# A change to a kernel

A Trainium2 kernel in Tile. Each change is traced through the code before it is run; then its result is given, and at the end why.

## The inputs

From the reference program:

~~~python
D_MODEL = 1024
BATCH = 1
SEQ = 256
DEPTH = 2
M_MLSTM = 512
MLSTM_HEADS = 4
MLSTM_HEAD_DIM = M_MLSTM // MLSTM_HEADS
CHUNK = 128
CONV_WIDTH = 5
FORGET_BIAS_LO = 3.0
FORGET_BIAS_HI = 6.0
M_FOURIER = 256
FOURIER_GROUPS = 4
FOURIER_GROUP_DIM = M_FOURIER // FOURIER_GROUPS
M_S5 = 256
S5_GROUP = 16
S5_GROUPS = M_S5 // S5_GROUP
S5_STATE = 64
DT_MIN = 1e-3
DT_MAX = 1e-1
N_BRANCHES = 3
D_FF = 4 * D_MODEL
EPS = 1e-6
OFF_Q = 0
OFF_K = OFF_Q + M_MLSTM
OFF_V = OFF_K + M_MLSTM
OFF_O = OFF_V + M_MLSTM
OFF_IG = OFF_O + M_MLSTM
OFF_FG = OFF_IG + 2 * MLSTM_HEADS
OFF_FOURIER = OFF_FG + 2 * MLSTM_HEADS
OFF_S5 = OFF_FOURIER + M_FOURIER
OFF_GATE = OFF_S5 + M_S5
N_IN = OFF_GATE + N_BRANCHES * D_MODEL
kernel_name = 'hybrid_mlstm_fnet_s5_encoder'
F32 = jnp.float32
~~~

## The kernel

This version passes the check below. Parts that the changes do not touch are left out, as marked.

~~~python
import math
from contextlib import ExitStack
import numpy as np
import concourse.bass as bass
import concourse.tile as tile
from concourse import mybir
from concourse._compat import with_exitstack
F32 = mybir.dt.float32
F32R = mybir.dt.float32r
AF = mybir.ActivationFunctionType
ALU = mybir.AluOpType
P = 128
D = 1024
S = 256
NT = S // P
DEPTH = 2
NK = D // P
NH = 4
DH = 128
M_ML = NH * DH
M_FO = 256
# ... lines 22 to 27 left out
D_FF = 4 * D
EPS = 1e-6
OFF_Q = 0
OFF_V = 2 * M_ML
OFF_O = OFF_V + M_ML
OFF_IG = OFF_O + M_ML
OFF_FG = OFF_IG + 2 * NH
OFF_FO = OFF_FG + 2 * NH
OFF_S5 = OFF_FO + M_FO
OFF_GATE = OFF_S5 + M_S5
N_IN = OFF_GATE + 3 * D
NIGF = OFF_S5 - OFF_IG
JN = S // 2
CW = 5
# ... lines 42 to 46 left out
INV_2PI = 1.0 / (2.0 * math.pi)
# ... lines 48 to 53 stand in the diff
C_M2 = C_JT + JN
# ... lines 55 to 57 left out
NCST = C_HP + 2
def shape_constants():
# ... lines 60 to 65 left out
    same = (p[:, None] // FO_DIM) == (p[None, :] // FO_DIM)
# ... lines 67 to 80 left out
    c[:, C_M8] = p < NH
    c[:, C_M8 + 1] = p >= NH
    c[:, C_HP] = math.pi / 2
# ... lines 84 to 90 stand in the diff
    ROFF[_n] = _o
# ... lines 92 to 94 left out
def encoder_kernel(ctx: ExitStack, tc: tile.TileContext, a: dict, out: bass.AP, dbg=None):
# ... lines 96 to 99 left out
    wp = ctx.enter_context(tc.tile_pool(name="wp", bufs=3))
    bp = ctx.enter_context(tc.tile_pool(name="bp", bufs=7))
    tp = ctx.enter_context(tc.tile_pool(name="tp", bufs=8))
    sp = ctx.enter_context(tc.tile_pool(name="sp", bufs=2))
    mmp = ctx.enter_context(tc.tile_pool(name="mmp", bufs=4, space=PSUM))
    accp = ctx.enter_context(tc.tile_pool(name="accp", bufs=4, space=PSUM))
    dp = ctx.enter_context(tc.tile_pool(name="dp", bufs=2, space=DRAM))
    uid = [0]
    def nm(s):
        uid[0] += 1
        return f"{s}_{uid[0]}"
    def mm_ps():
        return mmp.tile([P, 512], F32, tag="mm", name=nm("mm"))
    def acc_ps():
        return accp.tile([P, 512], F32, tag="acc", name=nm("acc"))
    def ring(shape, dt=F32):
        return bp.tile(shape, dt, tag="ring", name=nm("ring"))
    def t1k(shape=None, dt=F32):
        return tp.tile(shape or [P, S], dt, tag="t1k", name=nm("t1k"))
    def small(shape, tag, bufs=2):
        return sp.tile(shape, F32, tag=tag, name=nm(tag), bufs=bufs)
    def per(shape, name, dt=F32):
        return cp.tile(shape, dt, tag=name, name=name)
    act = nc.scalar.activation
    V = nc.vector
    G = nc.gpsimd
    stt = V.scalar_tensor_tensor
    mm = nc.tensor.matmul
    def dump(name, ap):
        if dbg is not None and name in dbg:
            nc.sync.dma_start(dbg[name], ap)
    x_sb = per([P, NT, D], "x_sb")
    xin = a["x"]
    for t in range(NT):
        nc.sync.dma_start(x_sb[:, t, :], xin[0, t * P:(t + 1) * P, :])
    cst = per([P, NCST], "cst")
    nc.scalar.dma_start(cst, a["cst"])
# ... lines 137 to 142 stand in the diff
    QT = per([P, 2, 2, 2, 2, P], "QT")
    Wt = per([P, 2, 2, 2 * NGP, 2, GC], "Wt")
    Kbd = per([P, 2, 2, 4, 32], "Kbd")
    tabC = per([P, 2 * NGP, JN], "tabC")
    tabS = per([P, 2 * NGP, JN], "tabS")
# ... lines 148 to 170 stand in the diff
            for c in range(2):
# ... lines 172 to 189 stand in the diff
        V.tensor_scalar(k, xin, 1.0 / math.log(2.0), MAGIC, ALU.mult, ALU.add)
        V.tensor_scalar(k, k, MAGIC, None, ALU.subtract)
        stt(r, k, -LN2_1, xin, ALU.mult, ALU.add)
# ... lines 193 to 201 left out
    def log1p_cols(o, e, shape, tag):
# ... lines 203 to 209 left out
        for n in (11, 9, 7, 5, 3):
# ... lines 211 to 251 stand in the diff
            nc.scalar.dma_start(rows[o:o + n, :], src)
        b = a["b_in"]
        put("s5b", b[l, OFF_S5:OFF_GATE].rearrange("(r c) -> r c", c=P))
        put("qkb", b[l, OFF_Q:OFF_V].rearrange("(r c) -> r c", c=P))
        put("ob", b[l, OFF_O:OFF_IG].rearrange("(r c) -> r c", c=P))
        put("gb", b[l, OFF_GATE:N_IN].rearrange("(r c) -> r c", c=P))
# ... lines 258 to 265 stand in the diff
        transpose(ps[:, :NROW], rows[:NROW, :], NROW)
        c = per([P, NROW], f"pc{l}")
        V.tensor_copy(c, ps[:, :NROW])
        ch = per([P, NROW], f"pch{l}")
        V.tensor_scalar(ch, c, 0.5, None, ALU.mult)
        pc.append(c)
        pch.append(ch)
    def col(l, name, i=0, n=1, half=False):
        t = pch[l] if half else pc[l]
        return t[:, ROFF[name] + i:ROFF[name] + i + n]
    def s5_rows():
# ... lines 277 to 287 left out
        nc.scalar.dma_start(lim, a["s5_lam_im"].rearrange("l d (gp g) p -> (l d gp) (g p)", g=2))
# ... lines 289 to 294 stand in the diff
        dtb = dt.unsqueeze(2).broadcast_to([R, 2, NST])
        V.tensor_tensor(b3(X), b3(lre), dtb, ALU.mult)
        V.tensor_tensor(b3(th), b3(lim), dtb, ALU.mult)
        tn = rt("tn")
        act(tn, X, AF.Tanh, scale=0.5)
# ... lines 300 to 303 left out
        stt(E, tn, 2.0, om, ALU.mult, ALU.mult)
# ... lines 305 to 310 stand in the diff
        stt(r, kk, -TWO_PI_3, r, ALU.mult, ALU.add)
        V.tensor_scalar(r, r, SIN_MAX, -SIN_MAX, ALU.min, ALU.max)
        s1 = rt("s1")
        sh = rt("sh")
        act(s1, r, AF.Sin)
        act(sh, r, AF.Sin, scale=0.5)
# ... lines 317 to 322 left out
        stt(lm1, cm1, 1.0, E, ALU.add, ALU.mult)
        V.tensor_add(lm1, lm1, cm1)
        V.tensor_scalar(stk[:, 2, :], lm1, 1.0, None, ALU.add)
# ... lines 326 to 331 stand in the diff
        V.tensor_mul(d2, lim, lim)
# ... lines 333 to 335 left out
        n2 = rt("n2")
# ... lines 337 to 342 left out
        V.tensor_sub(n1, n1, n2)
        V.tensor_mul(stk[:, 1, :], n1, den)
        ps = acc_ps()
# ... lines 346 to 351 stand in the diff
        wb = pcol(5).unsqueeze(2).broadcast_to([P, W16, JN])
        jb = cst[:, C_JT:C_JT + JN].unsqueeze(1).broadcast_to([P, W16, JN])
        G.tensor_tensor(tabC, wb, jb, ALU.mult)
        V.tensor_scalar(tabS, tabC, MAGIC, None, ALU.add)
        V.tensor_scalar(tabS, tabS, MAGIC, None, ALU.subtract)
        G.tensor_tensor(tabC, tabC, tabS, ALU.subtract)
# ... lines 358 to 363 stand in the diff
        tm = buf[:, 1536:2048].rearrange("p (r g c) -> p r g c", r=2, c=GC)
        for i, n in enumerate(("s5_b_re", "s5_b_im")):
            nc.sync.dma_start(braw[:, i], a[n][l].rearrange("d (gp g) p c -> (g p) (d gp) c", g=2))
        def cmul(ore, oim, ar, ai, br, bi, t1, t2, conj=False):
# ... lines 368 to 372 left out
            G.tensor_tensor(oim, t1, t2, ALU.subtract if conj else ALU.add)
        def bc(i):
# ... lines 375 to 380 stand in the diff
            for t in range(2):
                G.tensor_tensor(Qbd[:, r, t], bb[:, r, t].unsqueeze(2).broadcast_to([P, W16, 2, GC]), m2, ALU.mult)
        for r in range(2):
            for t in range(2):
                ps = acc_ps()
# ... lines 386 to 391 stand in the diff
            for dup in range(2):
                nc.sync.dma_start(crow[:, i, :, dup, :], src)
        for r in range(2):
            ps = acc_ps()
            for q in range(4):
# ... lines 397 to 408 stand in the diff
                for r in range(2):
                    for g4 in range(4):
                        g = d * NGP + ct * 4 + g4
# ... lines 412 to 414 left out
        V.tensor_tensor(Kbd.rearrange("p d c g k -> p (d c) g k"),
                        kp[:, :P].rearrange("p (q k) -> p q k", k=32).unsqueeze(2).broadcast_to([P, 4, 4, 32]),
                        cst[:, C_M4:C_M4 + 4].unsqueeze(1).unsqueeze(3).broadcast_to([P, 4, 4, 32]), ALU.mult)
        for d in range(2):
# ... lines 419 to 431 stand in the diff
                    for tau in range(2):
# ... lines 433 to 439 stand in the diff
                            elif d == 0:
                                mm(bp4[g4][:, o + 1:o + JN], w, zsT[rows, ct, 1, 0:JN - 1], start=False, stop=True,
                                   skip_group_check=True)
# ... lines 443 to 475 stand in the diff
            for e in range(2):
                mm(yv[:, ct, e, :], Kbd[:, 1 - e, ct].rearrange("p g k -> p (g k)"), zsT[:, ct, e, :],
                   start=(ct == 0 and e == 0), stop=False, skip_group_check=True)
        for d in range(2):
            for ct in range(2):
                for e in range(2):
                    for r in range(2):
                        for g4 in range(4):
# ... lines 484 to 492 stand in the diff
            act(q, y, AF.Square)
# ... lines 494 to 497 left out
            stt(g, q, 1.0, y, ALU.add, ALU.mult)
            ej = lambda t: t.rearrange("p (e j) -> p e j", e=2)
# ... lines 500 to 550 stand in the diff
        act(ab, fgv, AF.Abs)
# ... lines 552 to 561 stand in the diff
        kw = dict(skip_group_check=True)
        mm(cps[:, 0:4], le, nl[:, 0, 0:4], start=True, stop=True, **kw)
# ... lines 564 to 570 left out
        r8 = small([P, NT, 8], "r8", 1)
# ... lines 572 to 577 left out
        M8 = sp.tile([8, S], F32, tag="M8", name=nm("M8"), bufs=1)
        Mf = sp.tile([8, S], F32, tag="Mf", name=nm("Mf"), bufs=1)
# ... lines 580 to 590 stand in the diff
        for t in range(NT):
            transpose(cps2[:, t * 8:t * 8 + 8], M8[:, t * P:(t + 1) * P], 8)
# ... lines 593 to 599 stand in the diff
                go = gi if t == d else Gx[d]
# ... lines 601 to 640 stand in the diff
            for jt in range(NT):
                mm(sps[jt][:, :S], qk[:, NH + h, jt * P:(jt + 1) * P], qk[:, h, :], start=True, stop=True)
            pt = {}
            for d in range(2):
                for jt in range(NT):
# ... lines 646 to 655 stand in the diff
                    js = [j for j in range(NT) if (j <= t if d == 0 else j >= t)]
                    for i, j in enumerate(js):
# ... lines 658 to 662 left out
                V.tensor_tensor(rd, rd, em[:, t].rearrange("p (d h) -> p d h", d=2)[:, :, h], ALU.max)
                V.reciprocal(rd, rd)
# ... lines 665 to 673 stand in the diff
        for t in range(NT):
            for h in range(NH):
# ... lines 676 to 692 stand in the diff
                transpose(ps[:, t * P:(t + 1) * P], hm[:, t, h, :])
            og = t1k()
# ... lines 695 to 706 stand in the diff
            hi, lo = wo[k]
# ... lines 708 to 727 stand in the diff
                        k == 0, k == 1)
                for i, pp in ((1, p2), (0, p1)):
                    for k in range(2):
                        o = i * 2 * P + c * P
                        mm3(pp[:, :S], gu[0][:, k, o:o + P], gu[1][:, k, o:o + P], yg[0][:, k, :], yg[1][:, k, :],
# ... lines 733 to 739 stand in the diff
                act(s2, p2[:, :S], AF.Tanh, scale=0.5, bias=col(l, "bg", 8 + n, half=True))
                z1 = t1k()
# ... lines 742 to 745 left out
                m_ = t1k()
                stt(m_, th3[0][:, n, :], 1.0, pm[:, :S], ALU.add, ALU.mult)
# ... lines 748 to 815 stand in the diff
def kernel(**inputs):
# ... lines 817 to 819 left out
    arrays, aps = {}, {}
    host = {n: np.ascontiguousarray(inputs[n]) for n in _INS}
    host["cst"] = shape_constants()
    for n, v in host.items():
# ... lines 824 to 830 stand in the diff
~~~

## The check

Each version is built for the chip and then run in the instruction-level simulator with its race detector on. The run must end, and the outputs must be finite and agree with the reference within bounds. A version can fail by a data race, a semaphore race, a deadlock, NaN or inf, wrong values, a read of memory that it has not written, or a refusal by the build. The simulator fills memory that was never written with NaN and refuses most reads of bytes that still belong to an earlier tile. Tile gives a tile its slot at its first write; tiles of one tag take their slots in the order in which the code first writes them, while other ready work may be reordered; a deadlock over slots is found when the kernel is built. The race detector takes semaphore waits and drains, with what follows from them, as order. Queue order serves between TensorE's matmuls and transposes, except in the row-tile case below; on another engine it does not order a compute instruction's write after an earlier compute instruction's read, whatever the distance. It also counts as data races, when nothing orders them, two engines on one PSUM bank and 32-partition quadrant, reads included; two matmuls from different row tiles of one tiling mode into one bank and quadrant; and two Pool instructions in which different Q7 cores both read or both write the same 16 partitions, the cores being counted from each operand's start partition. A wait on an engine's compute instruction covers its earlier compute instructions. Most reads of SBUF or PSUM bytes last written under another tensor's name are refused, padding included.

## Change 1, to the kernel above

~~~diff
--- before.py
+++ after.py
@@ -48,6 +48,7 @@
 MAGIC = 12582912.0
 SIN_MAX = 3.1415925
 SIN_TURN = 6.2831850
+ROOT_D = math.sqrt(D)
 GELU_C = math.sqrt(2.0 / math.pi)
 C_ID, C_LE, C_GE, C_CD, C_SD, C_CS = 0, 128, 256, 384, 512, 640
 C_JT = C_CS + 2 * 2 * S
@@ -84,7 +85,7 @@
     c[:, C_HP + 1] = -0.5
     return c.astype(np.float32)
 ROWS = [("s5b", 2), ("qkb", 8), ("ob", 4), ("gb", 24), ("cw", 40), ("cb", 8), ("ng", 4),
-        ("gm", 8), ("gf", 8), ("bg", 16), ("sd", 2)]
+        ("bg", 16), ("sd", 2)]
 ROFF = {}
 _o = 0
 for _n, _c in ROWS:
@@ -137,6 +138,7 @@
     ident = cst[:, C_ID:C_ID + P]
     ones = per([P, P], "ones")
     G.memset(ones, 1.0)
+    junk = per([P, 512], "junk", mybir.dt.bfloat16)
     hT = [per([P, NK, S], f"hT{i}", F32R) for i in range(2)]
     v_sb = per([P, NT, NH, DH + 1], "v_sb")
     G.memset(v_sb[:, :, :, DH:DH + 1], 1.0)
@@ -148,23 +150,37 @@
     par = per([P, 6, 32], "par")
     def transpose(o, i, k=P):
         nc.tensor.transpose(o, i, cst[:k, C_ID:C_ID + k])
-    def wunit(pieces, shape):
+    def wunit(pieces, shape, in_ring=False):
         raw = wp.tile(shape, F32, tag="raw", name=nm("raw"))
-        hi = wp.tile(shape, F32R, tag="whi", name=nm("whi"))
-        lo = wp.tile(shape, F32R, tag="wlo", name=nm("wlo"))
+        if in_ring:
+            both = ring([P, 2] + shape[1:], F32R)
+            hi, lo = both[:, 0], both[:, 1]
+        else:
+            hi = wp.tile(shape, F32R, tag="whi", name=nm("whi"))
+            lo = wp.tile(shape, F32R, tag="wlo", name=nm("wlo"))
         for dst, src in pieces:
             nc.sync.dma_start(dst(raw), src)
         act(hi, raw, AF.Copy)
         V.tensor_sub(lo, raw, hi.bitcast(F32))
         return hi, lo
-    def wcols(w, k0, kn, c0, cn):
+    def wcols(w, k0, kn, c0, cn, in_ring=False):
         return wunit([(lambda r: r, w[k0 * P:(k0 + kn) * P, c0:c0 + cn].rearrange("(k p) c -> p k c", p=P))],
-                     [P, kn, cn])
+                     [P, kn, cn], in_ring)
     def mm3(o, lhi, llo, rhi, rlo, start, stop):
         mm(o, lhi, rhi, start=start, stop=False)
         mm(o, lhi, rlo, start=False, stop=False)
         mm(o, llo, rhi, start=False, stop=stop)
-    def wstat_pair(w, c0, nk, ahi, alo, kper=4):
+    side = []
+    def tick(budget):
+        while side and budget > 0:
+            try:
+                budget -= next(side[0])
+            except StopIteration:
+                side.pop(0)
+    def flush():
+        while side:
+            tick(1e9)
+    def wstat_pair(w, c0, nk, ahi, alo, kper=4, budget=0.0):
         ps = [mm_ps() for _ in range(2)]
         for k0 in range(0, nk, kper):
             hi, lo = wcols(w, k0, kper, c0, 2 * P)
@@ -172,18 +188,57 @@
                 for k in range(kper):
                     mm3(ps[c][:, :S], hi[:, k, c * P:(c + 1) * P], lo[:, k, c * P:(c + 1) * P],
                         ahi[:, k0 + k, :], alo[:, k0 + k, :], k0 + k == 0, k0 + k == nk - 1)
+            tick(budget)
         return ps
-    def rstd_of(ss, n):
-        if n == 2:
-            s1 = small([P, 1], "rs1")
-            G.tensor_tensor(s1, ss[:, 0:1], ss[:, 1:2], ALU.add)
-        else:
-            s1 = ss[:, 0:1]
-        s2 = small([P, 1], "rs2")
-        G.tensor_scalar(s2, s1, 1.0 / D, EPS, ALU.mult, ALU.add)
-        s3 = small([P, 1], "rs3")
+    def rstd_of(ss):
+        s2 = small([P, 1], "rs2", 4)
+        G.tensor_scalar(s2, ss[:, 0:1], ss[:, 1:2], D * EPS, ALU.add, ALU.add)
+        s3 = small([P, 1], "rs3", 4)
         G.tensor_tensor(s3, s2, cst[:, C_HP + 1:C_HP + 2], ALU.pow)
         return s3
+    def half(c):
+        return slice(c * 512, (c + 1) * 512)
+    def w2k():
+        return sp.tile([P, 512], F32, tag="w2k", name=nm("w2k"), bufs=4)
+    def prenorm(t, g):
+        ss = small([P, 2], "ss", 4)
+        for c in range(2):
+            act(junk, x_sb[:, t, half(c)], AF.Square, accum_out=ss[:, c:c + 1])
+        rs = rstd_of(ss)
+        for c in range(2):
+            h = w2k()
+            stt(h, x_sb[:, t, half(c)], rs, g[:, half(c)], ALU.mult, ALU.mult)
+            ps = acc_ps()
+            for k in range(4):
+                transpose(ps[:, k * P:(k + 1) * P], h[:, k * P:(k + 1) * P])
+            o = [hT[i][:, c * 4:(c + 1) * 4, t * P:(t + 1) * P] for i in range(2)]
+            p3 = ps.rearrange("p (k q) -> p k q", k=4)
+            act(o[0], p3, AF.Copy, scale=ROOT_D)
+            stt(o[1], p3, ROOT_D, o[0].bitcast(F32), ALU.mult, ALU.subtract)
+    def postnorm(t, ps, g, store=False):
+        ss = small([P, 2], "ss", 4)
+        fg = []
+        for c in range(2):
+            act(junk, ps[c], AF.Square, accum_out=ss[:, c:c + 1])
+            f = w2k()
+            stt(f, ps[c], ROOT_D, g[:, half(c)], ALU.mult, ALU.mult)
+            fg.append(f)
+        rs = rstd_of(ss)
+        for c in range(2):
+            xv = x_sb[:, t, half(c)]
+            stt(xv, fg[c], rs, xv, ALU.mult, ALU.add)
+            if store:
+                nc.sync.dma_start(out[0, t * P:(t + 1) * P, half(c)], xv)
+    def load_gains(gpre, gpost):
+        gg = ring([P, 2, D])
+        for i, src in enumerate((gpre, gpost)):
+            if src is not None:
+                nc.sync.dma_start(gg[:, i, :], src.partition_broadcast(P))
+        return gg
+    def bcast_load(tag, src, n):
+        tl = sp.tile([P, n], F32, tag=tag, name=nm(tag), bufs=1)
+        nc.sync.dma_start(tl, src.partition_broadcast(P))
+        return tl
     def exp_cols(o, xin, shape, tag):
         k, r, p = (small(shape, f"{tag}{i}", 1) for i in range(3))
         ki = sp.tile(shape, mybir.dt.int32, tag=f"{tag}i", name=nm("ki"), bufs=1)
@@ -211,41 +266,9 @@
             stt(p, p, 1.0 / n, q, ALU.add, ALU.mult)
         V.tensor_scalar(p, p, 2.0, 2.0, ALU.mult, ALU.add)
         V.tensor_mul(o, p, s)
-    def prenorm(t, gcol):
-        ss = small([P, 2], "ss")
-        for c in range(2):
-            junk = sp.tile([P, 512], F32, tag="w2k", name=nm("junk"), bufs=3)
-            act(junk, x_sb[:, t, c * 512:(c + 1) * 512], AF.Square, accum_out=ss[:, c:c + 1])
-        rs = rstd_of(ss, 2)
-        for c in range(2):
-            h = sp.tile([P, 512], F32, tag="w2k", name=nm("hn"), bufs=3)
-            V.tensor_scalar(h, x_sb[:, t, c * 512:(c + 1) * 512], rs, None, ALU.mult)
-            ps = acc_ps()
-            for k in range(4):
-                transpose(ps[:, k * P:(k + 1) * P], h[:, k * P:(k + 1) * P])
-            for k in range(4):
-                kk = c * 4 + k
-                g = gcol[:, kk:kk + 1]
-                act(hT[0][:, kk, t * P:(t + 1) * P], ps[:, k * P:(k + 1) * P], AF.Copy, scale=g)
-                stt(hT[1][:, kk, t * P:(t + 1) * P], ps[:, k * P:(k + 1) * P], g,
-                    hT[0][:, kk, t * P:(t + 1) * P].bitcast(F32), ALU.mult, ALU.subtract)
-    def postnorm(t, ps, gbc):
-        ss = small([P, 2], "ss")
-        for c in range(2):
-            junk = sp.tile([P, 512], F32, tag="w2k", name=nm("junk"), bufs=3)
-            act(junk, ps[c], AF.Square, accum_out=ss[:, c:c + 1])
-        rs = rstd_of(ss, 2)
-        for c in range(2):
-            y = sp.tile([P, 512], F32, tag="w2k", name=nm("pn"), bufs=3)
-            stt(y, ps[c], rs, gbc[:, c * 512:(c + 1) * 512], ALU.mult, ALU.mult)
-            V.tensor_add(x_sb[:, t, c * 512:(c + 1) * 512], x_sb[:, t, c * 512:(c + 1) * 512], y)
-    def bcast_load(tag, src, n):
-        tl = sp.tile([P, n], F32, tag=tag, name=nm(tag), bufs=1)
-        nc.sync.dma_start(tl, src.partition_broadcast(P))
-        return tl
     pc, pch = [], []
     def load_columns(l):
-        rows = sp.tile([P, P], F32, tag="prow", name=nm("prow"), bufs=1)
+        rows = w2k()[:, 0:P]
         def put(name, src):
             o = ROFF[name]
             n = dict(ROWS)[name]
@@ -258,8 +281,6 @@
         put("cw", a["conv_w"][l].rearrange("w (r c) -> (w r) c", c=P))
         put("cb", a["conv_b"][l].rearrange("(r c) -> r c", c=P))
         put("ng", a["mlstm_norm_g"][l].rearrange("(r c) -> r c", c=P))
-        put("gm", a["g_mix_pre"][l].rearrange("(r c) -> r c", c=P))
-        put("gf", a["g_ffn_pre"][l].rearrange("(r c) -> r c", c=P))
         put("bg", a["b_glu"][l].rearrange("(r c) -> r c", c=P))
         put("sd", a["s5_d"][l].rearrange("g c -> (g c)").rearrange("(r c) -> r c", c=P))
         ps = acc_ps()
@@ -289,6 +310,7 @@
         nc.scalar.dma_start(ld, a["s5_log_dt"].rearrange("l d (gp g) -> (l d gp) g", g=2))
         dt = rt("dt", 2)
         exp_cols(dt, ld, [R, 2], "ex")
+        yield 3.0
         X = rt("X")
         th = rt("th")
         b3 = lambda t: t.rearrange("r (g p) -> r g p", g=2)
@@ -305,6 +327,7 @@
         kk = rt("kk")
         V.tensor_scalar(kk, th, INV_2PI, MAGIC, ALU.mult, ALU.add)
         V.tensor_scalar(kk, kk, MAGIC, None, ALU.subtract)
+        yield 1.0
         r = rt("r")
         stt(r, kk, -TWO_PI_1, th, ALU.mult, ALU.add)
         stt(r, kk, -TWO_PI_2, r, ALU.mult, ALU.add)
@@ -326,6 +349,7 @@
         V.tensor_mul(stk[:, 3, :], mag, s1)
         V.tensor_mul(stk[:, 4, :], mag, mag)
         V.tensor_scalar(stk[:, 5, :], r, INV_2PI, None, ALU.mult)
+        yield 1.5
         den = rt("den")
         d2 = rt("d2")
         V.tensor_mul(den, lre, lre)
@@ -346,6 +370,7 @@
         for i in range(6):
             transpose(ps[:, i * R:(i + 1) * R], stk[:, i, :], R)
         V.tensor_copy(par, ps[:, :6 * R])
+        yield 1.5
     def s5_tables(l):
         W16 = 2 * NGP
         pcol = lambda i: par[:, i, l * W16:(l + 1) * W16]
@@ -358,6 +383,7 @@
         act(tabS, tabC, AF.Sin, scale=SIN_TURN)
         act(tabC, tabC, AF.Abs)
         act(tabC, tabC, AF.Sin, scale=-SIN_TURN, bias=cst[:, C_HP:C_HP + 1])
+        yield 2.0
         buf = ring([P, 2048])
         braw = buf[:, 0:512].rearrange("p (r g c) -> p r g c", r=2, c=GC)
         bb = buf[:, 512:1536].rearrange("p (r t g c) -> p r t g c", r=2, t=2, c=GC)
@@ -375,6 +401,7 @@
             return pcol(i).unsqueeze(2).broadcast_to([P, W16, GC])
         cmul(bb[:, 0, 0], bb[:, 1, 0], bc(0), bc(1), braw[:, 0], braw[:, 1], tm[:, 0], tm[:, 1])
         cmul(bb[:, 0, 1], bb[:, 1, 1], bc(2), bc(3), bb[:, 0, 0], bb[:, 1, 0], tm[:, 0], tm[:, 1])
+        yield 0.5
         Qbd = ring([P, 2, 2, W16, 2, GC])
         m2 = cst[:, C_M2:C_M2 + 2].unsqueeze(1).unsqueeze(3).broadcast_to([P, W16, 2, GC])
         for r in range(2):
@@ -386,6 +413,7 @@
                 for q in range(4):
                     transpose(ps[:, q * P:(q + 1) * P], Qbd[:, r, t, q * 4:(q + 1) * 4])
                 act(QT[:, r, t], ps, AF.Copy)
+        yield 0.5
         crow = ring([P, 2, 4, 2, NST])
         for i, n in enumerate(("s5_c_re", "s5_c_im")):
             src = a[n][l].rearrange("d g c p -> (d g c) p").rearrange("(q r) p -> r q p", r=P)
@@ -397,12 +425,14 @@
                 transpose(ps[:, q * P:(q + 1) * P], crow[:, r, q])
             mk = cst[:, C_M2 + 2 * r:C_M2 + 2 * r + 2].unsqueeze(1).unsqueeze(3).broadcast_to([P, W16, 2, GC])
             V.tensor_tensor(Wt[:, r, 0], ps.rearrange("p (g h c) -> p g h c", h=2, c=GC), mk, ALU.mult)
+        yield 1.0
         tw = ring([P, 2, W16, 32])
         f3 = lambda t: t.rearrange("p g h c -> p g (h c)")
         def bc32(i):
             return pcol(i).unsqueeze(2).broadcast_to([P, W16, 32])
         cmul(f3(Wt[:, 0, 1]), f3(Wt[:, 1, 1]), bc32(2), bc32(3), f3(Wt[:, 0, 0]), f3(Wt[:, 1, 0]),
              tw[:, 0], tw[:, 1], conj=True)
+        yield 0.5
         kp = acc_ps()
         for d in range(2):
             for ct in range(2):
@@ -419,13 +449,13 @@
             for ct in range(2):
                 kv = Kbd[:, d, ct].rearrange("p g k -> p (g k)")
                 stt(kv, ident, col(l, "sd", ct), kv, ALU.mult, ALU.add)
-    def s5_branch(l, zsT):
-        t1 = ring([P, 4, 2, 2, JN])
-        t2 = ring([P, 4, 2, 2, JN])
-        Z = [ring([P, 4, 2, 2, JN]) for _ in range(2)]
+        yield 1.5
+    def s5_branch(l, zsT, yg, Z):
         for d in range(2):
             tc4 = tabC[:, d * NGP:(d + 1) * NGP].rearrange("p (c g) j -> p g c j", g=4)
             ts4 = tabS[:, d * NGP:(d + 1) * NGP].rearrange("p (c g) j -> p g c j", g=4)
+            rot = lambda t, g4: t[:, g4].unsqueeze(2).broadcast_to([P, 2, 2, JN])
+            v4 = lambda t: t.rearrange("p (c r j) -> p c r j", c=2, r=2)
             bp4 = [acc_ps() for _ in range(4)]
             for ct in range(2):
                 for r in range(2):
@@ -433,7 +463,7 @@
                         for g4 in range(4):
                             rows = slice(32 * g4, 32 * g4 + 32)
                             o = (ct * 2 + r) * JN
-                            w = QT[rows, r, tau, d * 2 + ct] if False else QT[rows, r, tau, d, ct, :]
+                            w = QT[rows, r, tau, d, ct, :]
                             if tau == 0:
                                 mm(bp4[g4][:, o:o + JN], w, zsT[rows, ct, d, :], start=True, stop=False,
                                    skip_group_check=True)
@@ -443,33 +473,33 @@
                             else:
                                 mm(bp4[g4][:, o:o + JN - 1], w, zsT[rows, ct, 0, 1:JN], start=False, stop=True,
                                    skip_group_check=True)
-            for g4 in range(4):
-                bv = bp4[g4].rearrange("p (c r j) -> p c r j", c=2, r=2)
-                cb = tc4[:, g4].unsqueeze(2).broadcast_to([P, 2, 2, JN])
-                sb = ts4[:, g4].unsqueeze(2).broadcast_to([P, 2, 2, JN])
-                V.tensor_tensor(t1[:, g4], bv, cb, ALU.mult)
-                V.tensor_tensor(t2[:, g4], bv, sb, ALU.mult)
-            part = lambda t, r: t[:, :, :, r, :].rearrange("p g c j -> p (g c) j")
+                    yield 0.3
             zz = Z[d]
             plus, minus = (ALU.add, ALU.subtract) if d == 0 else (ALU.subtract, ALU.add)
-            V.tensor_tensor(part(zz, 0), part(t1, 0), part(t2, 1), plus)
-            V.tensor_tensor(part(zz, 1), part(t1, 1), part(t2, 0), minus)
             for g4 in range(4):
+                zg = zz[:, g4]
+                t1, t2 = v4(w2k()), v4(w2k())
+                V.tensor_tensor(t1, v4(bp4[g4]), rot(tc4, g4), ALU.mult)
+                V.tensor_tensor(t2, v4(bp4[g4]), rot(ts4, g4), ALU.mult)
+                yield 1.2
+                V.tensor_tensor(zg[:, :, 0], t1[:, :, 0], t2[:, :, 1], plus)
+                V.tensor_tensor(zg[:, :, 1], t1[:, :, 1], t2[:, :, 0], minus)
                 for ct in range(2):
                     g = l * 2 * NGP + d * NGP + ct * 4 + g4
                     rho = par[:, 4, g:g + 1].broadcast_to([P, JN])
                     for r in range(2):
-                        zv = zz[:, g4, ct, r, :]
+                        zv = zg[:, ct, r, :]
                         if d == 1:
                             zv = zv[:, ::-1]
                         V.tensor_tensor_scan(zv, rho, zv, 0.0, ALU.mult, ALU.add)
-            for g4 in range(4):
-                cb = tc4[:, g4].unsqueeze(2).broadcast_to([P, 2, 2, JN])
-                sb = ts4[:, g4].unsqueeze(2).broadcast_to([P, 2, 2, JN])
-                V.tensor_tensor(t1[:, g4], zz[:, g4], cb, ALU.mult)
-                V.tensor_tensor(t2[:, g4], zz[:, g4], sb, ALU.mult)
-            V.tensor_tensor(part(zz, 0), part(t1, 0), part(t2, 1), minus)
-            V.tensor_tensor(part(zz, 1), part(t1, 1), part(t2, 0), plus)
+                yield 1.5
+                t1, t2 = v4(w2k()), v4(w2k())
+                V.tensor_tensor(t1, zg, rot(tc4, g4), ALU.mult)
+                V.tensor_tensor(t2, zg, rot(ts4, g4), ALU.mult)
+                yield 1.2
+                V.tensor_tensor(zg[:, :, 0], t1[:, :, 0], t2[:, :, 1], minus)
+                V.tensor_tensor(zg[:, :, 1], t1[:, :, 1], t2[:, :, 0], plus)
+                yield 0.7
         yp = acc_ps()
         yv = yp.rearrange("p (c e j) -> p c e j", c=2, e=2)
         for ct in range(2):
@@ -484,9 +514,7 @@
                             g = d * NGP + ct * 4 + g4
                             mm(yv[32 * g4:32 * g4 + 32, ct, e, :], Wt[:, r, e if d == 0 else 1 - e, g],
                                Z[d][:, g4, ct, r, :], start=False, stop=(d == 1 and r == 1), skip_group_check=True)
-        yg = [per([P, 2, S], f"yg{i}", F32R) if l == 0 else yg_t[i] for i in range(2)]
-        if l == 0:
-            yg_t.extend(yg)
+        yield 0.0
         for ct in range(2):
             y = yp[:, ct * S:(ct + 1) * S]
             q = t1k()
@@ -500,51 +528,8 @@
             tok = lambda t: t.rearrange("p (j e) -> p e j", e=2)
             act(tok(yg[0][:, ct]), ej(g), AF.Copy, scale=0.5)
             stt(tok(yg[1][:, ct]), ej(g), 0.5, tok(yg[0][:, ct]).bitcast(F32), ALU.mult, ALU.subtract)
-        return yg
-    yg_t = []
-    qk_scale = 0.25 * DH ** -0.5
-    def mixer(l):
-        w = a["w_in"][l]
-        hhi, hlo = hT
-        bc_igf = bcast_load("bcigf", a["b_in"][l, OFF_IG:OFF_S5], NIGF)
-        bc_v = bcast_load("bcv", a["b_in"][l, OFF_V:OFF_O], M_ML)
-        zf = per([P, NT, NIGF], "zf") if l == 0 else zf_t[0]
-        if l == 0:
-            zf_t.append(zf)
-        igf = [wcols(w, 4 * i, 4, OFF_IG, NIGF) if False else None for i in range(2)]
-        units = [wunit([(lambda r: r, w[k0 * P:(k0 + 3) * P if k0 < 6 else D, OFF_IG:OFF_S5]
-                         .rearrange("(k p) c -> p k c", p=P))], [P, min(3, NK - k0), NIGF]) for k0 in (0, 3, 6)]
-        for t in range(NT):
-            ps = mm_ps()
-            for k in range(NK):
-                hi, lo = units[k // 3]
-                mm3(ps[:, :NIGF], hhi[:, k, t * P:(t + 1) * P], hlo[:, k, t * P:(t + 1) * P],
-                    hi[:, k % 3, :], lo[:, k % 3, :], k == 0, k == NK - 1)
-            V.tensor_add(zf[:, t, :], ps[:, :NIGF], bc_igf)
-        zsT = per([P, 2, 2, JN], "zsT") if l == 0 else zs_t[0]
-        if l == 0:
-            zs_t.append(zsT)
-        ps = wstat_pair(w, OFF_S5, NK, hhi, hlo)
-        for c in range(2):
-            act(zsT[:, c].rearrange("p e j -> p j e"), ps[c][:, :S].rearrange("p (j e) -> p j e", e=2),
-                AF.Identity, bias=col(l, "s5b", c))
-        yg = s5_branch(l, zsT)
-        qk = ring([P, 8, S])
-        for c2 in range(4):
-            ps = wstat_pair(w, OFF_Q + c2 * 2 * P, NK, hhi, hlo)
-            for c in range(2):
-                i = c2 * 2 + c
-                z = t1k([P, S + CW - 1])
-                G.memset(z[:, 0:2], 0.0)
-                G.memset(z[:, S + 2:S + 4], 0.0)
-                act(z[:, 2:S + 2], ps[c][:, :S], AF.Identity, bias=col(l, "qkb", i))
-                u = t1k()
-                V.tensor_scalar(u, z[:, 0:S], col(l, "cw", i), col(l, "cb", i), ALU.mult, ALU.add)
-                for j in range(1, CW):
-                    stt(u, z[:, j:j + S], col(l, "cw", j * 8 + i), u, ALU.mult, ALU.add)
-                th = t1k()
-                act(th, u, AF.Tanh, scale=0.5)
-                stt(qk[:, i, :], th, 1.0, u, ALU.add, ALU.mult)
+            yield 1.2
+    def stabilisers(l, zf, st):
         fgv = zf[:, :, 2 * NH:4 * NH]
         igv = zf[:, :, 0:2 * NH]
         ab = small([P, NT, 8], "ab", 1)
@@ -552,10 +537,12 @@
         nab = small([P, NT, 8], "nab", 1)
         act(nab, ab, AF.Copy, scale=-1.0)
         exp_cols(ab, nab, [P, NT, 8], "ey")
+        yield 1.3
         log1p_cols(ab, ab, [P, NT, 8], "ey")
         nl = small([P, NT, 8], "nl", 1)
         V.tensor_scalar(nl, fgv, -1.0, 0.0, ALU.mult, ALU.max)
         V.tensor_add(nl, nl, ab)
+        yield 1.3
         cps = acc_ps()
         le = cst[:, C_LE:C_LE + P]
         ge = cst[:, C_GE:C_GE + P]
@@ -580,11 +567,12 @@
         zero8 = cst[0:8, C_M2 + 1:C_M2 + 2].broadcast_to([8, S])
         V.tensor_tensor_scan(Mf, zero8, R8, 0.0, ALU.add, ALU.max)
         V.tensor_tensor_scan(M8[:, ::-1], zero8, R8[:, ::-1], 0.0, ALU.add, ALU.max)
+        yield 1.0
         V.tensor_scalar(M8, M8, cst[0:8, C_M8 + 1:C_M8 + 2], None, ALU.mult)
         stt(M8, Mf, cst[0:8, C_M8:C_M8 + 1], M8, ALU.mult, ALU.add)
         md = dp.tile([8, S], F32, tag="md", name=nm("md"))
         nc.sync.dma_start(md, M8)
-        Gm = ring([P, 8, S])
+        Gm = st["Gm"]
         nc.sync.dma_start(Gm.rearrange("p r s -> p (r s)"),
                           md.rearrange("r s -> (r s)").partition_broadcast(P))
         cps2 = acc_ps()
@@ -593,7 +581,7 @@
         em = small([P, NT, 8], "em", 1)
         V.tensor_sub(em, cum, cps2[:, 0:16].rearrange("p (t c) -> p t c", t=NT))
         act(em, em, AF.Exp)
-        Gx = [sp.tile([P, NH, P], F32, tag="w2k", name=nm("gx"), bufs=3) for _ in range(2)]
+        Gx = [sp.tile([P, NH, P], F32, tag="gx", name=nm("gx"), bufs=2) for _ in range(2)]
         for d in range(2):
             for t in range(NT):
                 gi = Gm[:, d * NH:(d + 1) * NH, t * P:(t + 1) * P]
@@ -601,40 +589,37 @@
                 sg = 1 if d == 0 else -1
                 G.affine_select(go, gi, pattern=[[0, NH], [sg, P]], compare_op=ALU.is_ge, fill=1e30, base=0,
                                 channel_multiplier=-sg)
-        vps = [mm_ps() for _ in range(NT)]
-        for k0 in range(0, NK, 2):
-            hi, lo = wcols(w, k0, 2, OFF_V, M_ML)
-            for t in range(NT):
-                for k in range(2):
-                    mm3(vps[t], hhi[:, k0 + k, t * P:(t + 1) * P], hlo[:, k0 + k, t * P:(t + 1) * P],
-                        hi[:, k, :], lo[:, k, :], k0 + k == 0, k0 + k == NK - 1)
-        for t in range(NT):
-            V.tensor_tensor(v_sb[:, t, :, 0:DH], vps[t].rearrange("p (h c) -> p h c", h=NH),
-                            bc_v.rearrange("p (h c) -> p h c", h=NH), ALU.add)
-        fo_y = ring([P, 2, 2, S], F32R)
+        st.update(r8=r8, em=em, Gx=Gx)
+        yield 1.0
+    def fourier(zf, fo_y):
         for c in range(2):
             ps = acc_ps()
             for k in range(NT):
                 mm(ps, zf[:, k, 4 * NH + c * P:4 * NH + (c + 1) * P],
                    cst[:, C_CS + k * 2 * S:C_CS + (k + 1) * 2 * S], start=k == 0, stop=k == NT - 1)
-            pq = sp.tile([P, 2, S], F32, tag="w2k", name=nm("pq"), bufs=3)
+            pq = w2k()
             act(pq, ps, AF.Copy)
             ps2 = acc_ps()
-            mm(ps2[:, :S], cst[:, C_CD:C_CD + P], pq[:, 0], start=True, stop=False)
-            mm(ps2[:, :S], cst[:, C_SD:C_SD + P], pq[:, 1], start=False, stop=True)
+            mm(ps2[:, :S], cst[:, C_CD:C_CD + P], pq[:, 0:S], start=True, stop=False)
+            mm(ps2[:, :S], cst[:, C_SD:C_SD + P], pq[:, S:2 * S], start=False, stop=True)
             act(fo_y[:, 0, c, :], ps2[:, :S], AF.Copy)
             V.tensor_sub(fo_y[:, 1, c, :], ps2[:, :S], fo_y[:, 0, c, :].bitcast(F32))
-        oth = per([P, NH, S], "oth") if l == 0 else oth_t[0]
-        if l == 0:
-            oth_t.append(oth)
-        for c2 in range(2):
-            ps = wstat_pair(w, OFF_O + c2 * 2 * P, NK, hhi, hlo)
-            for c in range(2):
-                i = c2 * 2 + c
-                act(oth[:, i, :], ps[c][:, :S], AF.Tanh, scale=0.5, bias=col(l, "ob", i, half=True))
-        hm = per([P, NT, NH, DH], "hm") if l == 0 else hm_t[0]
-        if l == 0:
-            hm_t.append(hm)
+            yield 0.6
+    def conv_silu(l, qk, i):
+        z = qk[:, i, :]
+        u = t1k()
+        V.tensor_scalar(u, z, col(l, "cw", 2 * 8 + i), col(l, "cb", i), ALU.mult, ALU.add)
+        for j in (0, 1, 3, 4):
+            o = j - 2
+            lo_, hi_ = max(0, -o), S - max(0, o)
+            stt(u[:, lo_:hi_], z[:, lo_ + o:hi_ + o], col(l, "cw", j * 8 + i), u[:, lo_:hi_], ALU.mult, ALU.add)
+        yield 1.6
+        th = t1k()
+        act(th, u, AF.Tanh, scale=0.5)
+        stt(z, th, 1.0, u, ALU.add, ALU.mult)
+        yield 0.4
+    def cells(l, qk, st):
+        r8, em, Gm, Gx = (st[k] for k in ("r8", "em", "Gm", "Gx"))
         mv = small([P, NT * NH, 2], "mv", 1)
         for h in range(NH):
             sps = [acc_ps() for _ in range(NT)]
@@ -646,10 +631,10 @@
                     t0, t1_ = (jt * P, S) if d == 0 else (0, (jt + 1) * P)
                     e = t1k()
                     gsrc = Gm[:, d * NH + h, :] if t1_ - t0 == S else Gx[d][:, h, :]
-                    act(e[:, t0:t1_], gsrc, AF.Exp, scale=-1.0,
-                        bias=r8[:, jt, d * NH + h:d * NH + h + 1])
+                    act(e[:, t0:t1_], gsrc, AF.Exp, scale=-1.0, bias=r8[:, jt, d * NH + h:d * NH + h + 1])
                     stt(e[:, t0:t1_], sps[jt][:, t0:t1_], qk_scale, e[:, t0:t1_], ALU.mult, ALU.mult)
                     pt[d, jt] = e
+            yield 1.2
             for t in range(NT):
                 nps = acc_ps()
                 for d in range(2):
@@ -665,9 +650,10 @@
                 tmp = t1k([P, DH])
                 act(tmp, nps[:, 0:DH], AF.Copy, scale=rd[:, 0:1])
                 stt(hm[:, t, h, :], nps[:, 256:256 + DH], rd[:, 1:2], tmp, ALU.mult, ALU.add)
-                st = small([P, 6], "bst", 4)
-                V.bn_stats(st, hm[:, t, h, :])
-                V.bn_aggr(mv[:, t * NH + h, :], st)
+                bs = small([P, 6], "bst", 4)
+                V.bn_stats(bs, hm[:, t, h, :])
+                V.bn_aggr(mv[:, t * NH + h, :], bs)
+                yield 0.8
         rsd = small([P, NT * NH], "rsd", 1)
         G.tensor_scalar(rsd, mv[:, :, 1], 1.0, EPS, ALU.mult, ALU.add)
         G.tensor_tensor(rsd, rsd, cst[:, C_HP + 1:C_HP + 2].broadcast_to([P, NT * NH]), ALU.pow)
@@ -676,17 +662,8 @@
                 i = t * NH + h
                 V.tensor_scalar(hm[:, t, h, :], hm[:, t, h, :], mv[:, i, 0:1], rsd[:, i:i + 1],
                                 ALU.subtract, ALU.mult)
-        th3 = []
-        for g in range(3):
-            tg = ring([P, NK, S])
-            for c2 in range(4):
-                ps = wstat_pair(w, OFF_GATE + g * D + c2 * 2 * P, NK, hhi, hlo)
-                for c in range(2):
-                    i = c2 * 2 + c
-                    act(tg[:, i, :], ps[c][:, :S], AF.Tanh, scale=0.5, bias=col(l, "gb", g * 8 + i, half=True))
-            th3.append(tg)
-        ym = ring([P, 2, NH, S], F32R)
-        ymr = [ym[:, 0], ym[:, 1]]
+            yield 0.6
+    def cell_out(l, ym):
         for h in range(NH):
             ps = acc_ps()
             for t in range(NT):
@@ -695,12 +672,83 @@
             V.tensor_scalar(og, oth[:, h, :], 1.0, col(l, "ng", h, half=True), ALU.add, ALU.mult)
             y = t1k()
             V.tensor_tensor(y, ps[:, :S], og, ALU.mult)
-            act(ymr[0][:, h, :], y, AF.Copy)
-            V.tensor_sub(ymr[1][:, h, :], y, ymr[0][:, h, :].bitcast(F32))
+            act(ym[:, 0, h, :], y, AF.Copy)
+            V.tensor_sub(ym[:, 1, h, :], y, ym[:, 0, h, :].bitcast(F32))
+            yield 0.9
+    qk_scale = 0.25 * DH ** -0.5
+    zf = per([P, NT, NIGF], "zf")
+    zsT = per([P, 2, 2, JN], "zsT")
+    yg = [per([P, 2, S], f"yg{i}", F32R) for i in range(2)]
+    oth = per([P, NH, S], "oth")
+    hm = per([P, NT, NH, DH], "hm")
+    hhi, hlo = hT
+    def mixer(l):
+        w = a["w_in"][l]
+        B = MIX_TICK
+        bc_igf = bcast_load("bcigf", a["b_in"][l, OFF_IG:OFF_S5], NIGF)
+        bc_v = w2k()
+        nc.sync.dma_start(bc_v, a["b_in"][l, OFF_V:OFF_O].partition_broadcast(P))
+        iu = [wunit([(lambda r: r, w[k0 * P:min(k0 + 3, NK) * P, OFF_IG:OFF_S5].rearrange("(k p) c -> p k c", p=P))],
+                    [P, min(3, NK - k0), NIGF]) for k0 in (0, 3, 6)]
+        vu = [wcols(w, k0, 2, OFF_V, M_ML, in_ring=True) for k0 in range(0, NK, 2)]
+        for t in range(NT):
+            tt = slice(t * P, (t + 1) * P)
+            ps = mm_ps()
+            for k in range(NK):
+                hi, lo = iu[k // 3]
+                mm3(ps[:, :NIGF], hhi[:, k, tt], hlo[:, k, tt], hi[:, k % 3, :], lo[:, k % 3, :], k == 0, k == NK - 1)
+            V.tensor_add(zf[:, t, :], ps[:, :NIGF], bc_igf)
+            ps = mm_ps()
+            for k in range(NK):
+                hi, lo = vu[k // 2]
+                mm3(ps, hhi[:, k, tt], hlo[:, k, tt], hi[:, k % 2, :], lo[:, k % 2, :], k == 0, k == NK - 1)
+            V.tensor_tensor(v_sb[:, t, :, 0:DH], ps.rearrange("p (h c) -> p h c", h=NH),
+                            bc_v.rearrange("p (h c) -> p h c", h=NH), ALU.add)
+        ps = wstat_pair(w, OFF_S5, NK, hhi, hlo)
+        for c in range(2):
+            act(zsT[:, c].rearrange("p e j -> p j e"), ps[c][:, :S].rearrange("p (j e) -> p j e", e=2),
+                AF.Identity, bias=col(l, "s5b", c))
+        if l == 0:
+            for _ in s5_rows():
+                pass
+            for _ in s5_tables(0):
+                pass
+        Z = [ring([P, 4, 2, 2, JN]) for _ in range(2)]
+        qk = ring([P, 8, S])
+        st = {"Gm": ring([P, 8, S])}
+        fo_y = ring([P, 2, 2, S], F32R)
+        side.append(stabilisers(l, zf, st))
+        side.append(fourier(zf, fo_y))
+        for c2 in range(4):
+            ps = wstat_pair(w, OFF_Q + c2 * 2 * P, NK, hhi, hlo, budget=B)
+            for c in range(2):
+                i = c2 * 2 + c
+                act(qk[:, i, :], ps[c][:, :S], AF.Identity, bias=col(l, "qkb", i))
+                side.append(conv_silu(l, qk, i))
+        side.append(s5_branch(l, zsT, yg, Z))
+        side.append(cells(l, qk, st))
+        for c2 in range(2):
+            ps = wstat_pair(w, OFF_O + c2 * 2 * P, NK, hhi, hlo, budget=B)
+            for c in range(2):
+                i = c2 * 2 + c
+                act(oth[:, i, :], ps[c][:, :S], AF.Tanh, scale=0.5, bias=col(l, "ob", i, half=True))
+        th3 = []
+        for g in range(3):
+            tg = ring([P, NK, S])
+            if g == 2:
+                ym = ring([P, 2, NH, S], F32R)
+                side.append(cell_out(l, ym))
+            for c2 in range(4):
+                ps = wstat_pair(w, OFF_GATE + g * D + c2 * 2 * P, NK, hhi, hlo, budget=B)
+                for c in range(2):
+                    i = c2 * 2 + c
+                    act(tg[:, i, :], ps[c][:, :S], AF.Tanh, scale=0.5, bias=col(l, "gb", g * 8 + i, half=True))
+            th3.append(tg)
+        flush()
         mix = [ring([P, NK, S], F32R) for _ in range(2)]
         aps = [[acc_ps() for _ in range(2)] for _ in range(NT)]
         wm, wf, wg = a["w_up_mlstm"][l], a["w_up_fourier"][l], a["w_glu"][l]
-        gbc = bcast_load("gpost", a["g_mix_post"][l], D)
+        wo = {}
         def outproj(k, tlist):
             if k not in wo:
                 wo[k] = wcols(a["w_out"][l], k, 1, 0, D)
@@ -708,20 +756,19 @@
             for t in tlist:
                 for c in range(2):
                     mm3(aps[t][c], mix[0][:, k, t * P:(t + 1) * P], mix[1][:, k, t * P:(t + 1) * P],
-                        hi[:, 0, c * 512:(c + 1) * 512], lo[:, 0, c * 512:(c + 1) * 512], k == 0, k == NK - 1)
-        wo = {}
+                        hi[:, 0, half(c)], lo[:, 0, half(c)], k == 0, k == NK - 1)
         fu = None
         for n2 in range(4):
-            mu = wcols(wm, 0, 4, n2 * 2 * P, 2 * P)
+            c0 = n2 * 2 * P
             if n2 % 2 == 0:
-                fu = wcols(wf, 0, 2, n2 * 2 * P, 4 * P)
-            c0 = n2 * 2 * P
+                fu = wcols(wf, 0, 2, c0, 4 * P)
             gu = wunit([(lambda r: r[:, :, 0:2 * P], wg[:, c0:c0 + 2 * P].rearrange("(k p) c -> p k c", p=P)),
                         (lambda r: r[:, :, 2 * P:4 * P], wg[:, D + c0:D + c0 + 2 * P].rearrange("(k p) c -> p k c", p=P))],
                        [P, 2, 4 * P])
+            mu = wcols(wm, 0, 4, c0, 2 * P)
             for c in range(2):
                 n = n2 * 2 + c
-                pf, pm, p1, p2 = mm_ps(), mm_ps(), mm_ps(), mm_ps()
+                pf, p2, p1, pm = mm_ps(), mm_ps(), mm_ps(), mm_ps()
                 for k in range(2):
                     o = ((n2 % 2) * 2 + c) * P
                     mm3(pf[:, :S], fu[0][:, k, o:o + P], fu[1][:, k, o:o + P], fo_y[:, 0, k, :], fo_y[:, 1, k, :],
@@ -733,7 +780,7 @@
                             k == 0, k == 1)
                 for k in range(NH):
                     mm3(pm[:, :S], mu[0][:, k, c * P:(c + 1) * P], mu[1][:, k, c * P:(c + 1) * P],
-                        ymr[0][:, k, :], ymr[1][:, k, :], k == 0, k == NH - 1)
+                        ym[:, 0, k, :], ym[:, 1, k, :], k == 0, k == NH - 1)
                 acc = t1k()
                 stt(acc, th3[1][:, n, :], 1.0, pf[:, :S], ALU.add, ALU.mult)
                 s2 = t1k()
@@ -748,68 +795,91 @@
                 V.tensor_add(acc, acc, m_)
                 act(mix[0][:, n, :], acc, AF.Copy, scale=0.5)
                 stt(mix[1][:, n, :], acc, 0.5, mix[0][:, n, :].bitcast(F32), ALU.mult, ALU.subtract)
-                if n >= 2:
+                if 2 <= n < NK - 1:
                     outproj(n - 2, range(NT))
+        gg = load_gains(a["g_ffn_pre"][l], a["g_mix_post"][l])
         for t in range(NT):
-            for k in (NK - 2, NK - 1):
+            for k in range(NK - 3, NK):
                 outproj(k, [t])
+            postnorm(t, aps[t], gg[:, 1])
+            prenorm(t, gg[:, 0])
+    def ffn(l):
+        w1, w2 = a["w_ffn1"][l], a["w_ffn2"][l]
+        last = l + 1 == DEPTH
+        NF = D_FF // P
+        hid, wf2 = {}, {}
+        def split(hd, i, src, ts):
+            act(hd[:, 0, i, ts], src, AF.Copy)
+            V.tensor_sub(hd[:, 1, i, ts], src, hd[:, 0, i, ts].bitcast(F32))
+        fu = [wcols(w1, k0, 2, 0, 4 * P, in_ring=True) for k0 in range(0, NK, 2)]
+        hd0 = ring([P, 2, 4, S], F32R)
         for t in range(NT):
-            postnorm(t, aps[t], gbc)
-    zf_t, zs_t, oth_t, hm_t = [], [], [], []
-    def ffn(l):
-        hhi, hlo = hT
-        w1, w2 = a["w_ffn1"][l], a["w_ffn2"][l]
-        gbc = bcast_load("gpost", a["g_ffn_post"][l], D)
+            tt = slice(t * P, (t + 1) * P)
+            ps = mm_ps()
+            for k in range(NK):
+                hi, lo = fu[k // 2]
+                mm3(ps, hhi[:, k, tt], hlo[:, k, tt], hi[:, k % 2, :], lo[:, k % 2, :], k == 0, k == NK - 1)
+            r = w2k()
+            act(r, ps, AF.Relu)
+            V.tensor_tensor(r, r, r, ALU.mult)
+            pt = mm_ps()
+            for i in range(4):
+                transpose(pt[:, i * P:(i + 1) * P], r[:, i * P:(i + 1) * P])
+            split(hd0, slice(0, 4), pt.rearrange("p (k q) -> p k q", k=4), tt)
+        for i in range(4):
+            hid[i] = (hd0, i)
         aps = [[acc_ps() for _ in range(2)] for _ in range(NT)]
-        NCH = D_FF // (2 * P)
-        hid = {}
         def f1(c):
-            ps = wstat_pair(w1, c * 2 * P, NK, hhi, hlo)
+            ps = wstat_pair(w1, c * 2 * P, NK, hhi, hlo, budget=FFN_TICK)
             hd = ring([P, 2, 2, S], F32R)
-            hr = [hd[:, i] for i in range(2)]
             for i in range(2):
                 r = t1k()
                 act(r, ps[i][:, :S], AF.Relu)
                 q = t1k()
                 V.tensor_tensor(q, r, r, ALU.mult)
-                act(hr[0][:, i, :], q, AF.Copy)
-                V.tensor_sub(hr[1][:, i, :], q, hr[0][:, i, :].bitcast(F32))
-            hid[c] = hr
-        def f2(c, tlist):
-            for k in range(2):
-                kk = c * 2 + k
-                if kk not in wf2:
-                    wf2[kk] = wcols(w2, kk, 1, 0, D)
-                hi, lo = wf2[kk]
-                for t in tlist:
-                    for n in range(2):
-                        mm3(aps[t][n], hid[c][0][:, k, t * P:(t + 1) * P], hid[c][1][:, k, t * P:(t + 1) * P],
-                            hi[:, 0, n * 512:(n + 1) * 512], lo[:, 0, n * 512:(n + 1) * 512],
-                            kk == 0, kk == 2 * NCH - 1)
-        wf2 = {}
-        f1(0)
-        for c in range(1, NCH):
+                split(hd, i, q, slice(0, S))
+                hid[c * 2 + i] = (hd, i)
+        def f2(kk, tlist):
+            if kk not in wf2:
+                wf2[kk] = wcols(w2, kk, 1, 0, D)
+            hi, lo = wf2[kk]
+            hd, i = hid[kk]
+            for t in tlist:
+                tt = slice(t * P, (t + 1) * P)
+                for n in range(2):
+                    mm3(aps[t][n], hd[:, 0, i, tt], hd[:, 1, i, tt], hi[:, 0, half(n)], lo[:, 0, half(n)],
+                        kk == 0, kk == NF - 1)
+        todo = 0
+        for c in range(2, NF // 2):
             f1(c)
-            f2(c - 1, range(NT))
+            while todo < 2 * c - 1 and todo < NF - 3:
+                f2(todo, range(NT))
+                todo += 1
+                if todo % 2 == 0 and todo >= 4 and c < NF // 2 - 1:
+                    break
+        while todo < NF - 3:
+            f2(todo, range(NT))
+            todo += 1
+        flush()
+        gg = load_gains(None if last else a["g_mix_pre"][l + 1], a["g_ffn_post"][l])
         for t in range(NT):
-            f2(NCH - 1, [t])
-        for t in range(NT):
-            postnorm(t, aps[t], gbc)
-    load_columns(0)
-    s5_rows()
-    s5_tables(0)
-    load_columns(1)
+            for kk in range(NF - 3, NF):
+                f2(kk, [t])
+            postnorm(t, aps[t], gg[:, 1], store=last)
+            if not last:
+                prenorm(t, gg[:, 0])
+    gg = load_gains(a["g_mix_pre"][0], None)
+    for t in range(NT):
+        prenorm(t, gg[:, 0])
     for l in range(DEPTH):
-        for t in range(NT):
-            prenorm(t, col(l, "gm", 0, 8))
+        load_columns(l)
+    for l in range(DEPTH):
         mixer(l)
-        for t in range(NT):
-            prenorm(t, col(l, "gf", 0, 8))
         if l + 1 < DEPTH:
-            s5_tables(l + 1)
+            side.append(s5_tables(l + 1))
         ffn(l)
-    for t in range(NT):
-        nc.sync.dma_start(out[0, t * P:(t + 1) * P, :], x_sb[:, t, :])
+MIX_TICK = 1.9
+FFN_TICK = 0.5
 _INS = ['x', 'g_mix_pre', 'g_mix_post', 'g_ffn_pre', 'g_ffn_post', 'w_in', 'b_in', 'conv_w', 'conv_b',
         'mlstm_norm_g', 'w_up_mlstm', 'w_up_fourier', 's5_lam_re', 's5_lam_im', 's5_log_dt', 's5_b_re', 's5_b_im',
         's5_c_re', 's5_c_im', 's5_d', 'w_glu', 'b_glu', 'w_out', 'w_ffn1', 'w_ffn2']
@@ -824,7 +894,7 @@
         arrays[f"in_{n}_dram"] = v
         aps[n] = nc.dram_tensor(f"in_{n}_dram", v.shape, mybir.dt.from_np(v.dtype), kind="ExternalInput").ap()
     out = nc.dram_tensor("out_0_dram", (1, S, D), F32, kind="ExternalOutput").ap()
-    with tile.TileContext(nc) as tc:
+    with tile.TileContext(nc, schedule_with_timeline_sim=True) as tc:
         encoder_kernel(tc, aps, out)
     r = _run(nc, [arrays], core_ids=[0])
     return r.results[0]["out_0_dram"]
~~~

### Trace

1. Hunks in order.
- Constants: `ROOT_D` is added; `gm` and `gf` leave `ROWS`.
- `junk`, a bf16 tile, is added.
- `wunit` may place hi/lo in one `ring` tile. `side`, `tick` and `flush` are added, and `wstat_pair` ticks after each weight unit.
- `rstd_of`, `prenorm` and `postnorm` are rewritten; `w2k` gets 4 slots; gains come through `ring`.
- `load_columns` stages its rows in a `w2k` tile.
- `s5_rows`, `s5_tables`, `s5_branch`, `stabilisers`, `fourier`, `conv_silu`, `cells` and `cell_out` become generators.
- `mixer` interleaves the last six of them with its projections. `ffn` gets a token-major first part and a delayed second matmul. The driver appends `s5_tables(l + 1)` to `side` before `ffn(l)`.
- `TileContext` takes `schedule_with_timeline_sim=True`.

2. Norm arithmetic. `s2 = ss0 + ss1 + D*EPS`, raised to -0.5, is the true reciprocal root divided by sqrt(D). `prenorm` restores the factor with `scale=ROOT_D` and with `ROOT_D` in the `stt`; `postnorm` has it in `stt(f, ps[c], ROOT_D, ...)`. The values agree. Could VectorE and ScalarE collide on one bank? In `prenorm` the `stt` reads `o[0]`, which the activation wrote. In `postnorm`, Tile serialises two engines on one bank within one tensor. Closed.

3. `junk` is bf16, but `accum_out` goes to fp32 `ss`. The Trainium skill says the accumulator output adds the fp32 results along the free dimension, so the narrow main output does not affect the sum. Nothing reads `junk`.

4. `load_columns`. The row counts are 2+8+4+24+40+8+4+16+2 = 108, and 108 rows of the tile are both written and transposed. No unwritten row is read.

5. `conv_silu`. Tap j reads `z[lo_+o:hi_+o]` with o = j-2. For j=0 this is `u[2:256]` from `z[0:254]`; for j=4, `u[0:254]` from `z[2:256]`; the centre tap initialises all of `u`. This equals zero padding by 2. The in-place write to `z` follows all the taps.

6. Does `mixer` exceed 7 ring slots? Each `wstat_pair` has nk=8, kper=4, so two ticks of 1.9. Pairs: 4 for q/k, 2 for o, 12 for gates, so 36 ticks.
- Tick 2 writes `Gm`; `qk` is first written after it; `fo_y` comes in tick 3.
- One conv costs 2.0, so the eight convs end in tick 11, where `s5_branch` starts. `Z[0]` is first written in tick 12, `Z[1]` in about tick 20.
- The gate tiles are first written after ticks 14, 22 and 30. The last reads of `Z` are emitted in about tick 28.
- Live before the third gate tile: `Gm`, `qk`, `fo_y`, `Z[0]`, `Z[1]` and two gate tiles, 7. It takes a slot of `Z`, whose last reads are earlier in code. `ym` takes the other.
- After `flush()`: three gate tiles, `ym`, `fo_y` and two `mix` tiles, again 7. No cycle shows.

7. PSUM in `mixer`. Up to `flush()` the main stream uses only `mm_ps`; the generators use `acc_ps`, and `tick` advances only `side[0]` until it ends. `bp4` takes 4 of the 4 acc slots and `yp` follows. `flush()` precedes the `aps` allocations of `mixer`. Closed.

8. PSUM in `ffn(0)`. Here `side` holds `s5_tables(1)`, which itself calls `acc_ps()`. `accp` has `bufs=4`, and `aps = [[acc_ps() for _ in range(2)] for _ in range(NT)]` is 4 tiles, held from the first `f2` until `postnorm`. Are all acc tiles of `s5_tables(1)` first written before `aps`?
- The `fu`/`hd0` part has no tick.
- The loop starts at c=2. `f1(2)` ticks twice with budget 0.5.
- First tick: the table chunk yields 2.0, budget -1.5, stop.
- Second tick: the `buf`/`cmul` chunk yields 0.5, budget 0, stop.
- `hd` of c=2 is written. Then `while todo < 2 * c - 1` is `todo < 3`, so `f2(0)`, `f2(1)` and `f2(2)` run with both t. `f2(0)` is the first write of all four `aps` tiles.
- No acc tile of `s5_tables(1)` has been written by then. All four acc slots now belong to `aps`.

9. What follows in code.
- `f1(3)`, first tick: `Qbd = ring(...)`, then four times `ps = acc_ps()`, transposes, `act(QT[:, r, t], ps, AF.Copy)`; yield 0.5, stop.
- `f1(3)`, second tick: `crow`, then two `acc_ps()` tiles from which `Wt[:, r, 0]` is written; yield 1.0, stop. Then `hd` of c=3 is written.
- `f1(4)`, first tick: `tw = ring(...)`, and `cmul(f3(Wt[:, 0, 1]), ..., f3(Wt[:, 0, 0]), f3(Wt[:, 1, 0]), tw[:, 0], tw[:, 1], conj=True)`; yield 0.5, stop.
- `f1(4)`, second tick: `kp = acc_ps()`. Then `hd` of c=4 is written.

10. Can reordering free the situation? The transposes into the first `ps` of chunk 3 need an acc slot, and their tile comes after `aps` in the order of first writes. A slot frees only after `postnorm`'s last read of an `aps` tile, which needs that tile's accumulation through `kk == NF - 1`, that is kk=31. The accumulation needs `hid[8]` and later, which lie in `hd` tiles of c=4 and later. Those are `ring` tiles whose first write follows that of `tw`.

11. Is `tw` really stuck? The bodies in `cmul` at lines 368 to 372 are partly left out, but the printed `G.tensor_tensor(oim, t1, t2, ...)` combines two products held in `t1` and `t2`, here `tw`, whose factors are `par` columns and `Wt[:, r, 0]`. `Wt[:, r, 0]` is read out of an acc tile by `V.tensor_tensor(Wt[:, r, 0], ps.rearrange(...), mk, ALU.mult)`. So `tw` waits for an acc slot.
The circle is: acc slot, end of `aps`, `hd` of c=4, first write of `tw`, `Wt[:, r, 0]`, acc slot. Moving ready work ahead breaks no link, since first writes in one tag keep code order.

12. Does a late `flush()` or a larger slot count help? `flush()` comes after the f2 loop and before `postnorm`, so it adds nothing before the first `f2`. The PSUM pools already take 4+4 banks of 8.

13. Remaining places. `w2k` is taken in pairs and released in order. `store=last` writes each output half after its `stt`. The SBUF total cannot be formed, since several shapes and tiles are left out. The effect of `schedule_with_timeline_sim=True` is not shown; it can reorder ready work, but the waits in step 10 are on slots and data.

14. Weighing. The norms, the convolution and the mixer's ring order hold. The interleaving of `s5_tables(1)` with `ffn(0)` gives a closed wait over the `acc` and `ring` slots, on every schedule, and slot cycles are found while the kernel is built, before any value is computed. The forecast is a deadlock; the residual doubt is an unseen build refusal or a more lenient order in the builder.

Verdict before the run: it deadlocks (chance of passing: 7 in 100).

### Result

The version deadlocked.

~~~text
DeadlockException: Deadlock detected!
Tile acc_579_3387 (needed by I-3388, InstMatmult from kernel.py::152) is waiting for a slot of tag 'acc' of pool 'accp' (bufs=4); all of that tag's slots are held by acc_546_3195, acc_547_3196, acc_548_3197, acc_549_3198.
Tile whi_673_3961 (needed by I-3964, InstActivation from kernel.py::163) is waiting for a slot of tag 'whi' of pool 'wp' (bufs=3); all of that tag's slots are held by whi_651_3832, whi_654_3850, whi_670_3943.
Tile t1k_668_3938 (needed by I-3939, InstTensorTensor from kernel.py::839) is waiting for a slot of tag 't1k' of pool 'tp' (bufs=8); all of that tag's slots are held by t1k_609_3599, t1k_611_3605, t1k_628_3710, t1k_630_3716, t1k_647_3821, t1k_649_3827, t1k_666_3932, t1k_667_3936.
Tile raw_688_4053 (needed by I-4056, InstDMACopy from kernel.py::162) is waiting for a slot of tag 'raw' of pool 'wp' (bufs=3); all of that tag's slots are held by raw_672_3960, raw_677_3980, raw_680_4010.
If the tiles on a line above must be live at the same time, raise bufs= for their tag or give some of them another tag.
  line 897, in kernel: with tile.TileContext(nc, schedule_with_timeline_sim=True) as tc:
~~~

## Trying a fix

Steps 8 to 10 found this fault: acc_546 to acc_549 are the four `aps` tiles of `ffn(0)`, and acc_579, first written by the `transpose` matmult at line 152, is a `ps` of `s5_tables(1)`. The table code needs PSUM slots that `aps` does not hold.

~~~diff
--- before.py
+++ after.py
@@ -410,5 +410,5 @@
         for r in range(2):
             for t in range(2):
-                ps = acc_ps()
+                ps = mm_ps()
                 for q in range(4):
                     transpose(ps[:, q * P:(q + 1) * P], Qbd[:, r, t, q * 4:(q + 1) * 4])
@@ -421,5 +421,5 @@
                 nc.sync.dma_start(crow[:, i, :, dup, :], src)
         for r in range(2):
-            ps = acc_ps()
+            ps = mm_ps()
             for q in range(4):
                 transpose(ps[:, q * P:(q + 1) * P], crow[:, r, q])
@@ -434,5 +434,5 @@
              tw[:, 0], tw[:, 1], conj=True)
         yield 0.5
-        kp = acc_ps()
+        kp = mm_ps()
         for d in range(2):
             for ct in range(2):
~~~

In code order a tick inside `wstat_pair` finds its two `mm` tiles live and adds one table tile at a time: three of four slots, and no wait on `aps`. Ring tiles reach at most seven, with `buf` free after `Qbd` and `hd0` after `f2(3)`. The PSUM total is unchanged. The risk left is a second fault in what the build had not reached: `mixer(1)`, `ffn(1)`, races or values. A pass is likelier than not. Chance of passing: 76 in 100.

The patched version passed the check.

The run confirms that the three `mm_ps()` calls let the build finish and that no second fault shows in the check; the patched version was not run on a chip. The patch cures the circular wait and keeps the interleaving. It gives up one thing: the table slices now share the four `mm` slots with `wstat_pair`. The three calls were tested together, so it is not proven that each is needed. That `buf` is free after `Qbd` rests in part on lines 412 to 414, between the request for `kp` and its use, which are left out.

## Why change 1 failed

Tiles of one tag get their slots at their first write, in code order, and keep them until their last use; the check's text gives the order. An `acc` tile whose first write comes after those of all four accumulators therefore cannot be one on which their completion depends. Before the change `s5_tables(l + 1)` ran whole before `ffn(l)`, so its `acc` tiles came first.

On a chip. The build stops while the instructions are being ordered, so no program exists and nothing reaches a chip.

The trace in hindsight. The forecast of a deadlock was right. Steps 8 to 11 decided it: `f2(0)` claims the four slots, and the first `ps` after `Qbd` then waits. Step 11 rested on left-out `cmul` lines and said so; the waiting `q` tiles of `f1` fit it, though the message prints no line for the tag `ring`.

Step 13 is wrong in saying that `w2k` is taken in pairs, since `bc_v`, `pq` and the `rows` of `load_columns` take it singly. It left the SBUF total open; the patched version changes only PSUM pools and passes, so the space suffices.

To carry over. When a generator that takes pool tiles is sliced into a loop, compare the first write of each of its tiles with the point where long-lived tiles of the same tag have taken every slot, and ask whether their end depends on that tile.
